# A change to a kernel

A Trainium2 kernel in Tile. Each change is traced through the code before it is run; then its result is given, and at the end why.

## The inputs

From the reference program:

~~~python
D_MODEL = 1024
BATCH = 1
SEQ = 512
DEPTH = 1
LRU_WIDTH = D_MODEL // 4
LRU_BLOCKS = 4
LRU_BLOCK_W = LRU_WIDTH // LRU_BLOCKS
LRU_CONV = 4
LRU_C = 8.0
GLA_HEADS = 4
GLA_DV = (D_MODEL // 4) // GLA_HEADS
GLA_DK = GLA_DV // 2
GLA_GATE_RANK = 16
GLA_TAU = 16.0
GLA_CHUNK = 64
MOBA_HEADS = 8
MOBA_DH = (D_MODEL // 2) // MOBA_HEADS
MOBA_BLOCK = 256
MOBA_TOPK = 3
MOBA_Q_CHUNK = 128
REL_BUCKETS = 32
REL_MAX_DIST = 128
D_FF = -(-8 * D_MODEL // (3 * 256)) * 256
GLA_QK_W = GLA_HEADS * GLA_DK
GLA_V_W = GLA_HEADS * GLA_DV
MOBA_W = MOBA_HEADS * MOBA_DH
D_MIX = LRU_WIDTH + GLA_V_W + MOBA_W
IN_SPLITS = (LRU_WIDTH, LRU_WIDTH, GLA_QK_W, GLA_QK_W, GLA_V_W, GLA_GATE_RANK, GLA_V_W, MOBA_W, MOBA_W, MOBA_W)
D_IN = sum(IN_SPLITS)
RMS_EPS = 1e-6
NEG_INF = -1e30
kernel_name = "hymba_rglru_gla_moba_sandwich"
_drawn_inputs = setup_inputs
def setup_inputs(seed: int = 0) -> dict:
    key = jax.random.key(seed)
    ks = jax.random.split(key, 24)
    f32 = jnp.float32
    L = DEPTH
    def nrm(k, shape, scale):
        return jax.random.normal(k, shape, f32) * scale
    u = jax.random.uniform(ks[12], (L, LRU_WIDTH), f32, 0.9, 0.999) ** (1.0 / LRU_C)
    return {
        'x': nrm(ks[0], (BATCH, SEQ, D_MODEL), 1.0),
        'pre_mix_norm': 1.0 + nrm(ks[1], (L, D_MODEL), 0.02),
        'post_mix_norm': 1.0 + nrm(ks[2], (L, D_MODEL), 0.02),
        'pre_ffn_norm': 1.0 + nrm(ks[3], (L, D_MODEL), 0.02),
        'post_ffn_norm': 1.0 + nrm(ks[4], (L, D_MODEL), 0.02),
        'w_in': nrm(ks[5], (L, D_MODEL, D_IN), D_MODEL ** -0.5),
        'w_out': nrm(ks[6], (L, D_MIX, D_MODEL), D_MIX ** -0.5),
        'lru_conv_w': nrm(ks[7], (L, LRU_CONV, LRU_WIDTH), LRU_CONV ** -0.5),
        'lru_conv_b': nrm(ks[8], (L, LRU_WIDTH), 0.01),
        'lru_wa': nrm(ks[9], (L, LRU_BLOCKS, LRU_BLOCK_W, LRU_BLOCK_W), LRU_BLOCK_W ** -0.5),
        'lru_ba': nrm(ks[10], (L, LRU_WIDTH), 0.01),
        'lru_wx': nrm(ks[11], (L, LRU_BLOCKS, LRU_BLOCK_W, LRU_BLOCK_W), LRU_BLOCK_W ** -0.5),
        'lru_bx': nrm(ks[13], (L, LRU_WIDTH), 0.01),
        'lru_lambda': jnp.log(u) - jnp.log1p(-u),
        'gla_gate_w2': nrm(ks[14], (L, GLA_GATE_RANK, GLA_QK_W), GLA_GATE_RANK ** -0.5),
        'gla_gate_b': nrm(ks[15], (L, GLA_QK_W), 0.01),
        'gla_norm': 1.0 + nrm(ks[16], (L, GLA_V_W), 0.02),
        'rel_bias': nrm(ks[17], (REL_BUCKETS, MOBA_HEADS), 0.2),
        'w_ffn_gate': nrm(ks[18], (L, D_MODEL, D_FF), D_MODEL ** -0.5),
        'w_ffn_up': nrm(ks[19], (L, D_MODEL, D_FF), D_MODEL ** -0.5),
        'w_ffn_down': nrm(ks[20], (L, D_FF, D_MODEL), D_FF ** -0.5),
    }
def setup_inputs(seed=0):
    import zlib
    import numpy as np
    out = dict(_drawn_inputs(seed))
    spreads = {}
    factors = {'post_mix_norm': 3.405,
     'pre_ffn_norm': 3.634,
     'post_ffn_norm': 17.602,
     'lru_ba': 64.0,
     'lru_bx': 64.0,
     'gla_gate_b': 8.0,
     'gla_norm': 4.248,
     'lru_conv_b': 4.052,
     'rel_bias': 3.23}
    for name, (base, spread) in spreads.items():
        noise = np.random.default_rng([zlib.crc32(name.encode()), seed]).standard_normal(out[name].shape)
        drawn = base * np.exp(spread * noise) if base else spread * noise
        out[name] = __import__('jax').numpy.asarray(drawn.astype(out[name].dtype))
    for name, factor in factors.items():
        out[name] = (out[name] * factor).astype(out[name].dtype)
    return out
~~~

## The kernel

This version passes the check below. Parts that the changes do not touch are left out, as marked.

~~~python
from contextlib import ExitStack
import numpy as np
import concourse.bass as bass
import concourse.tile as tile
from concourse import mybir
from concourse._compat import with_exitstack
from concourse.masks import make_identity
F32 = mybir.dt.float32
F32R = mybir.dt.float32r
AF = mybir.ActivationFunctionType
ALU = mybir.AluOpType
AX = mybir.AxisListType
PSUM = bass.MemoryType.PSUM
DRAM = bass.MemoryType.DRAM
S = 512
D = 1024
DC = D // 128
NT = S // 128
DFF = 2816
NF = DFF // 128
EPS = 1e-6
NEG = -1e30
HEADS = 8
BUCKETS = 32
REL_MAX = 128
ZW = 383
WARM = (19, 0)
LRU_D = 8.7
LRU_E = 1.6
GLA_D = 3.9
GLA_0 = 1.0
LATE_LO = True
LOADS = (1, 2, 2, 4)
START = "S0 R0 C00 C01 T01 D0 B1 R1 T00 H00 W1 L00 C11 C10 M00 H01 T11 L01 S2 T10 R2 H10 L10 H11 M01 M10 L11 M11 C20 T20 C21 W2 B3 T21 H20 R3 L20 M02 H21 M12 M20 C30 T30 H30 C31 L21 M21 M22 L30 T31 M30 H31 L31 M31 M32"
Z_D = 11.2
QK_D = 0.0
ENG = {mybir.EngineType.PE}
FINE_ATT = True
FINE_LRU = True
SM_D = 2.9
NEXT_D = 0.3
PT_D = 2.1
PT_0 = 3.2
KV_A = 4.2
KV_B = 0.0
ON_D = 1.8
GLR_D = 3.9
KET_D = 5.3
LRU_S = 2.9
LRU_0 = 4.3
QB = 1
QKB = 2
SPR_D = 0.3
def bucket_starts():
    n = np.arange(S)
    nf = np.maximum(n, 1).astype(np.float32)
    half = BUCKETS // 2
    large = half + (np.log(nf / np.float32(half)) / np.float32(np.log(REL_MAX / half))
                    * np.float32(BUCKETS - half)).astype(np.int32)
    b = np.where(n < half, n, np.minimum(large, BUCKETS - 1))
    return [int(np.searchsorted(b, i)) for i in range(BUCKETS)] + [S]
class Weave:
    def __init__(self):
        self.now = 0.0
        self.side = []
    def add(self, gen, delay=0.0):
        self.side.append([self.now + delay, gen, None])
# ... lines 68 to 81 left out
    def main(self, dur, fn):
        fn()
        self.now += dur
        self.run()
    def drain(self, idle=0.3):
        while self.side:
            self.now += idle
            self.run()
@with_exitstack
def tile_hybrid_layer(ctx: ExitStack, tc: tile.TileContext,
                      x, pre_mix_norm, post_mix_norm, pre_ffn_norm, post_ffn_norm, w_in, w_out,
                      conv_w, conv_b, wa, ba, wx, bx, lam, gate_w2, gate_b, gla_norm, rel_bias,
                      w_gate, w_up, w_down, out):
    nc = tc.nc
    V = nc.vector
    pool = lambda **k: ctx.enter_context(tc.tile_pool(**k))
    const = pool(name="const", bufs=1)
    wraw = pool(name="wraw", bufs=4)
    whl = pool(name="whl", bufs=4)
    small = pool(name="small", bufs=8)
    psum = pool(name="psum", bufs=4, space=PSUM)
    dram = pool(name="dram", bufs=1, space=DRAM)
    W = Weave()
    w_in, w_out, w_gate, w_up, w_down = (w[0] for w in (w_in, w_out, w_gate, w_up, w_down))
    def bank(tag):
        return psum.tile([128, 512], F32, name=tag, tag=tag)
    def split_psum(ph, hi, lo, scale=None):
        if scale is None:
            nc.scalar.activation(hi, ph, AF.Copy)
            V.tensor_tensor(out=lo, in0=ph, in1=hi.bitcast(F32), op=ALU.subtract)
        else:
            nc.scalar.activation(hi, ph, AF.Copy, scale=scale)
            V.scalar_tensor_tensor(out=lo, in0=ph, scalar=scale, in1=hi.bitcast(F32),
                                   op0=ALU.mult, op1=ALU.subtract)
    def split_sbuf(t, hi, lo, eng=None):
        nc.scalar.activation(hi, t, AF.Copy)
        (eng or V).tensor_tensor(out=lo, in0=t, in1=hi.bitcast(F32), op=ALU.subtract)
    def col_chunk(w, c0, nch, col, width):
        return w[c0 * 128:(c0 + nch) * 128, col:col + width].rearrange("(c p) n -> p c n", p=128)
    chunks = []
    def add(key, src, late=False):
        chunks.append((key, src, late))
    def add_cols(key, w, col, width=256, cuts=(4, 4)):
        c0 = 0
        for i, n in enumerate(cuts):
            add((key, i), col_chunk(w, c0, n, col, width))
            c0 += n
    GV_CUTS = (3, 3, 2)
    MV_CUTS = (2, 2, 2, 2)
    add_cols("gv", w_in, 768, 272, GV_CUTS)
    add_cols("lru_x", w_in, 0)
    add_cols("gqk", w_in, 512)
    add_cols("mq0", w_in, 1296)
    add_cols("mk0", w_in, 1808)
    add_cols("mv", w_in, 2320, 512, MV_CUTS)
    add_cols("mq1", w_in, 1552)
    add_cols("mk1", w_in, 2064)
    add_cols("lru_g", w_in, 256)
    add_cols("g_out", w_in, 1040)
    KORD = [4, 5, 0, 1, 2, 3, 6, 7]
    for i, k in enumerate(KORD):
        add(("wo", k), w_out[k * 128:(k + 1) * 128, :], i >= 4)
    for f in range(0, NF, 2):
        add_cols(("gate", f), w_gate, f * 128)
        add_cols(("up", f), w_up, f * 128)
    for f in range(NF):
        add(("down", f), w_down[f * 128:(f + 1) * 128, :])
    where = {c[0]: i for i, c in enumerate(chunks)}
    ready = {}
    state = dict(fine=True, load=0, split=0, ahead=0)
    late = {}
    def pump_load(n):
        while state["load"] < min(n, len(chunks)):
            key, src, _ = chunks[state["load"]]
            t = wraw.tile([128, 1024], F32, name="wraw")
            if len(src.shape) == 3:
                w = src.shape[1] * src.shape[2]
                dst = t[:, :w].rearrange("p (c n) -> p c n", c=src.shape[1])
            else:
                w = src.shape[1]
                dst = t[:, :w]
            nc.sync.dma_start(dst, src)
            ready[key] = (t, w, src.shape)
            state["load"] += 1
    def pump_split(n, eng=None):
        while state["split"] < min(n, len(chunks)):
            key, src, lt = chunks[state["split"]]
            if lt and "pool" not in late:
                break
            pump_load(state["split"] + 1)
            t, w, shp = ready[key]
            p = late["pool"] if lt else whl
            hi = p.tile([128, 1024], F32R, name="whi")
            lo = p.tile([128, 1024], F32R, name="wlo")
            for c in (slice(0, w // 2), slice(w // 2, w)) if state["fine"] else (slice(0, w),):
                split_sbuf(t[:, c], hi[:, c], lo[:, c], eng)
            if len(shp) == 3:
                hi, lo = (q[:, :w].rearrange("p (c n) -> p c n", c=shp[1]) for q in (hi, lo))
            ready[key] = (hi, lo)
            state["split"] += 1
    def get(key, ahead=None):
        i = where[key]
        ahead = state["ahead"] if ahead is None else ahead
        pump_split(i + 1)
        pump_load(i + 5)
        pump_split(i + 1 + ahead)
        return ready[key]
    mixp = tc.alloc_tile_pool(name="mixp", bufs=1, side="left")
    mixH = mixp.tile([128, 8, S], F32R, name="mixH")
    mixL = mixp.tile([128, 8, S], F32R, name="mixL")
    htp = tc.alloc_tile_pool(name="htp", bufs=1, side="left")
    hH = htp.tile([128, DC, S], F32R, name="hH")
    hL = htp.tile([128, DC, S], F32R, name="hL")
    sp = tc.alloc_tile_pool(name="startp", bufs=2, side="right")
    def rstd_of(ss, n, width):
        v = small.tile([128, 16], F32, name="rs")
        V.tensor_scalar(out=v[:, :n], in0=ss, scalar1=1.0 / width, scalar2=EPS, op0=ALU.mult, op1=ALU.add)
        o = small.tile([128, 16], F32, name="rstd")
        nc.gpsimd.tensor_tensor(out=o[:, :n], in0=v[:, :n], in1=mhalf[:, :n], op=ALU.pow)
        return o
    def square(t, pl, cs=slice(0, D)):
        junk = pl.tile([128, D], F32, name="nh")
        ss = small.tile([128, 1], F32, name="ss")
        nc.scalar.activation(junk[:, cs], xt[t][:, cs], AF.Square, accum_out=ss)
        return ss
    def transpose_half(t, h, dst_hi, dst_lo, half):
        p = bank("at")
        for c in range(4):
            cc = half * 4 + c
            nc.tensor.transpose(p[:, c * 128:(c + 1) * 128], h[:, cc * 128:(cc + 1) * 128], ident)
        pv = p.rearrange("p (c n) -> p c n", c=4)
        sl = (slice(None), slice(half * 4, half * 4 + 4), slice(t * 128, (t + 1) * 128))
        split_psum(pv, dst_hi[sl], dst_lo[sl])
    def post_norm(pl, po, xtile, g, dst=None):
        ss = small.tile([128, 2], F32, name="ss2")
        rs = small.tile([128, 2], F32, name="rs2")
        y = []
        for half in range(2):
            cs = slice(half * 512, (half + 1) * 512)
            junk = pl.tile([128, 512], F32, name="pj")
            nc.scalar.activation(junk, po[half], AF.Square, accum_out=ss[:, half:half + 1])
            if half == 0:
                V.tensor_scalar(out=ss[:, 0:1], in0=ss[:, 0:1], scalar1=EPS * D, scalar2=None, op0=ALU.add)
            else:
                V.tensor_scalar(out=rs[:, 0:1], in0=ss[:, 1:2], scalar1=ss[:, 0:1], scalar2=1.0 / D,
                                op0=ALU.add, op1=ALU.mult)
                nc.gpsimd.tensor_tensor(out=rs[:, 1:2], in0=rs[:, 0:1], in1=mhalf[:, :1], op=ALU.pow)
            yy = pl.tile([128, 512], F32, name="py")
            V.tensor_tensor(out=yy, in0=po[half], in1=g[:, cs], op=ALU.mult)
            y.append(yy)
        for half in range(2):
            cs = slice(half * 512, (half + 1) * 512)
            V.scalar_tensor_tensor(out=xtile[:, cs], in0=y[half], scalar=rs[:, 1:2], in1=xtile[:, cs],
                                   op0=ALU.mult, op1=ALU.add)
            if dst is not None:
                nc.sync.dma_start(dst[:, cs], xtile[:, cs])
    def mm3(ps, lh, ll, rh, rl, start, stop):
        nc.tensor.matmul(ps, lhsT=lh, rhs=rh, start=start, stop=False)
        nc.tensor.matmul(ps, lhsT=lh, rhs=rl, start=False, stop=False)
        nc.tensor.matmul(ps, lhsT=ll, rhs=rh, start=False, stop=stop)
    def unit_fm(ps, key, rh, rl, i, j, c, tok=slice(0, S)):
        hi, lo = get((key, i))
        cs = slice(j * 128, (j + 1) * 128)
        cc = 4 * i + c
        mm3(ps[j][:, tok], hi[:, c, cs], lo[:, c, cs], rh[:, cc, tok], rl[:, cc, tok], cc == 0, cc == DC - 1)
    def part_fm(ps, key, rh, rl, i, tok=slice(0, S), js=(0, 1)):
        for j in js:
            for c in range(4):
                W.main(0.645 * (tok.stop - tok.start) / S, lambda: unit_fm(ps, key, rh, rl, i, j, c, tok))
    def proj_fm(key):
        ps = [bank("mm") for _ in range(2)]
        for i in range(2):
            part_fm(ps, key, hH, hL, i)
        return ps
    def part_tm(o, key, width, cuts, t, i, late_lo=False):
        ts = slice(t * 128, (t + 1) * 128)
        c0 = sum(cuts[:i])
        def one(c, k):
            hi, lo = get((key, i))
            cc = c0 + c
            lhs, rhs = ((hH, hi), (hH, lo), (hL, hi))[k]
            nc.tensor.matmul(o, lhsT=lhs[:, cc, ts], rhs=rhs[:, c, :], start=cc == 0 and k == 0,
                             stop=cc == DC - 1 and k == 2)
        if late_lo:
            for k in range(3):
                for c in range(cuts[i]):
                    W.main(0.215 * width / S, lambda: one(c, k))
        else:
            for c in range(cuts[i]):
                def unit():
                    for k in range(3):
                        one(c, k)
                W.main(0.645 * width / S, unit)
    def proj_tm(key, width, cuts):
        ps = [bank("mm") for _ in range(NT)]
        for i in range(len(cuts)):
            for t in range(NT):
                part_tm(ps[t][:, :width], key, width, cuts, t, i)
        return ps
    HALVES = (slice(0, S // 2), slice(S // 2, S))
    xt = [sp.tile([128, D], F32, name=f"x{t}", bufs=1) for t in range(NT)]
    gsb = sp.tile([128, D], F32, name="gsb", bufs=1)
# ... lines 284 to 288 left out
    ident = const.tile([128, 128], F32)
    make_identity(nc, ident)
    mhalf = const.tile([128, 16], F32)
    nc.gpsimd.memset(mhalf, -0.5)
    NV = 19
    vcol = const.tile([128, NV], F32)
    vecs = {}
    def vec(name, j):
        c = vecs[name] + j
        return vcol[:, c:c + 1]
    pe_order = ctx.enter_context(tc.manual_schedule(engines=ENG))
    with tc.manual_schedule():
# ... lines 301 to 305 left out
        h = [sp.tile([128, D], F32, name=f"h{t}", bufs=1) for t in range(NT)]
        sums, rstd, tp, gv = {}, {}, {}, [bank("mm") for _ in range(NT)]
        def sq_act(t):
            sums[t] = square(t, sp)
        def sq_dve(t):
            junk = sp.tile([128, D], F32, name="nh")
            sums[t] = small.tile([128, 1], F32, name="ss")
            V.tensor_tensor_reduce(out=junk, in0=xt[t], in1=xt[t], op0=ALU.mult, op1=ALU.add,
                                   scale=1.0, scalar=0.0, accum_out=sums[t])
        def sq_both(t):
            a = square(t, sp, slice(0, D // 2))
            junk = sp.tile([128, D], F32, name="nh")
            b = small.tile([128, 1], F32, name="ss")
            cs = slice(D // 2, D)
            V.tensor_tensor_reduce(out=junk[:, cs], in0=xt[t][:, cs], in1=xt[t][:, cs], op0=ALU.mult, op1=ALU.add,
                                   scale=1.0, scalar=EPS * D, accum_out=b)
            sums[t] = (a, b)
        def rs(t):
            if isinstance(sums[t], tuple):
                a, b = sums[t]
                v = small.tile([128, 1], F32, name="ss")
                V.tensor_scalar(out=v, in0=a, scalar1=b, scalar2=1.0 / D, op0=ALU.add, op1=ALU.mult)
                rstd[t] = small.tile([128, 16], F32, name="rstd")
                nc.gpsimd.tensor_tensor(out=rstd[t][:, :1], in0=v, in1=mhalf[:, :1], op=ALU.pow)
            else:
                rstd[t] = rstd_of(sums[t], 1, D)
        def scale(t, half):
            cs = slice(half * 512, (half + 1) * 512)
            V.scalar_tensor_tensor(out=h[t][:, cs], in0=xt[t][:, cs], scalar=rstd[t][:, 0:1], in1=gsb[:, cs],
                                   op0=ALU.mult, op1=ALU.mult)
        def flip(t, half):
            p = tp[t, half] = bank("at")
            for c in range(4):
                cc = half * 4 + c
                nc.tensor.transpose(p[:, c * 128:(c + 1) * 128], h[t][:, cc * 128:(cc + 1) * 128], ident)
        def part(t, half):
            sl = (slice(None), slice(half * 4, half * 4 + 4), slice(t * 128, (t + 1) * 128))
            return tp[t, half].rearrange("p (c n) -> p c n", c=4), hH[sl], hL[sl]
        def hi(t, half):
            p, a, b = part(t, half)
            nc.scalar.activation(a, p, AF.Copy)
        def lo(t, half):
            p, a, b = part(t, half)
            V.tensor_tensor(out=b, in0=p, in1=a.bitcast(F32), op=ALU.subtract)
        def wsplit(i, eng):
            pump_split(i + 1, eng)
        def mm(t, i):
            part_tm(gv[t][:, :272], "gv", 272, GV_CUTS, t, i, LATE_LO)
        ops = dict(B=sq_both, S=sq_act, Q=sq_dve, R=rs, C=scale, T=flip, H=hi, L=lo, M=mm,
                   W=lambda i: wsplit(i, nc.gpsimd), D=lambda i: wsplit(i, V))
        for step in START.split():
            ops[step[0]](*(int(c) for c in step[1:]))
        state["ahead"] = 2
        state["fine"] = FINE_LRU
    sp.release()
    qkp = tc.alloc_tile_pool(name="qkp", bufs=1, side="right")
    kz = [qkp.tile([128, 2, S], F32R, name=f"kz{j}") for j in range(2)]
    vrow = const.tile([NV, 128], F32)
    r = 0
    for name, src, n in (("conv_w", conv_w, 8), ("conv_b", conv_b, 2), ("ba", ba, 2), ("bx", bx, 2),
                         ("lam", lam, 2), ("gate_b", gate_b, 1), ("gla_norm", gla_norm, 2)):
        if name == "conv_w":
            src = src[0].rearrange("w (a b) -> (w a) b", b=128)
        else:
            src = src.rearrange("o (a b) -> (o a) b", b=128)
        nc.sync.dma_start(vrow[r:r + n, :], src)
        vecs[name] = r
        r += n
    bdw = {}
    for nm, w in (("wa", wa), ("wx", wx)):
        t = htp.tile([128, 2, 128], F32, name=f"bd_{nm}")
        V.memset(t, 0.0)
        for half in range(2):
            nc.sync.dma_start(t[half * 64:(half + 1) * 64, :, half * 64:(half + 1) * 64],
                                w[0].rearrange("(j e) i o -> e i j o", e=2)[half])
        bdw[nm] = t
    gw2 = htp.tile([16, 128], F32, name="gw2")
    nc.sync.dma_start(gw2, gate_w2[0])
    pv = bank("at")
    nc.tensor.transpose(pv[:, :NV], vrow, ident[:NV, :NV])
    V.tensor_copy(vcol, pv[:, :NV])
    gp = tc.alloc_tile_pool(name="gp", bufs=1, side="right")
    def tg(shape=(128, S)):
        t = gp.tile([128, S + 3], F32, name="g", tag="g", bufs=10)
        if len(shape) == 3:
            return t[:, :shape[1] * shape[2]].rearrange("p (a b) -> p a b", a=shape[1])
        return t[:shape[0], :shape[1]]
    lamv = vcol[:, vecs["lam"]:vecs["lam"] + 2]
    sc = htp.tile([128, 16], F32, name="sc")
    e, z, z2, acc, m, w8, w4 = (sc[:, 2 * i:2 * i + 2] for i in range(7))
    lru_h = []
    ket = gp.tile([128, NT, 2, 128], F32, name="ket")
    vtok = gp.tile([128, NT, 256], F32, name="vtok")
    glr = gp.tile([128, NT, 16], F32, name="glr")
    rmask = htp.tile([128, 8, 64], F32, name="rmask")
    amask = htp.tile([128, 128], F32, name="amask")
    def softplus_lam():
        V.tensor_scalar(out=z, in0=lamv, scalar1=-1.0, scalar2=None, op0=ALU.mult)
        V.tensor_scalar(out=m, in0=z, scalar1=0.0, scalar2=None, op0=ALU.max)
        V.tensor_tensor(out=z, in0=lamv, in1=z, op=ALU.max)
        nc.scalar.activation(e, z, AF.Exp, scale=-1.0)
        V.tensor_scalar(out=z, in0=e, scalar1=2.0, scalar2=None, op0=ALU.add)
        V.reciprocal(z, z)
        V.tensor_tensor(out=z, in0=z, in1=e, op=ALU.mult)
        V.tensor_tensor(out=z2, in0=z, in1=z, op=ALU.mult)
        V.tensor_scalar(out=acc, in0=z2, scalar1=1.0 / 15, scalar2=1.0 / 13, op0=ALU.mult, op1=ALU.add)
        for d in (11, 9, 7, 5, 3, 1):
            V.tensor_tensor(out=acc, in0=acc, in1=z2, op=ALU.mult)
            V.tensor_scalar(out=acc, in0=acc, scalar1=1.0 / d, scalar2=None, op0=ALU.add)
        V.tensor_tensor(out=acc, in0=acc, in1=z, op=ALU.mult)
        V.scalar_tensor_tensor(out=m, in0=acc, scalar=2.0, in1=m, op0=ALU.mult, op1=ALU.add)
        V.tensor_scalar(out=w8, in0=m, scalar1=-8.0, scalar2=None, op0=ALU.mult)
        V.tensor_scalar(out=w4, in0=m, scalar1=4.0, scalar2=None, op0=ALU.mult)
    def lru_gen(ps):
        xcs, rs, us, las, lts = [], [], [], [], []
# ... lines 421 to 453 left out
        for j in range(2):
# ... lines 455 to 458 left out
            hh = mixp.tile([128, S], F32, name=f"lruh{j}")
# ... lines 460 to 463 left out
    def gla_gen():
# ... lines 465 to 474 left out
        V.tensor_scalar(out=gm, in0=pz, scalar1=vec("gate_b", 0), scalar2=0.0, op0=ALU.add, op1=ALU.min)
        nc.scalar.activation(ga, ga, AF.Exp, scale=-1.0)
        nc.scalar.activation(ga, ga, AF.Ln, bias=1.0)
        V.tensor_tensor(out=gm, in0=gm, in1=ga, op=ALU.subtract)
        V.tensor_tensor_scan(out=cum, data0=rmask.rearrange("p a b -> p (a b)"), data1=gm, initial=0.0,
                             op0=ALU.mult, op1=ALU.add)
# ... lines 481 to 484 left out
        V.tensor_tensor(out=e3.rearrange("p (a b) -> p a b", b=64),
                        in0=cum3[:, :, 63:64].to_broadcast([128, 8, 64]), in1=cum3, op=ALU.subtract)
# ... lines 487 to 489 left out
        ps = got["gqk"]
        qd, kd, ke = tg(), tg(), tg()
        V.tensor_tensor(out=ke, in0=ps[1], in1=e3, op=ALU.mult)
        V.scalar_tensor_tensor(out=qd, in0=ps[0], scalar=32.0 ** -0.5, in1=e1, op0=ALU.mult, op1=ALU.mult)
        V.tensor_tensor(out=kd, in0=ps[1], in1=e2, op=ALU.mult)
        qdz = gp.tile([128, NT, 4, 128], F32, name="qdz")
# ... lines 496 to 505 left out
        stt = gp.tile([128, 8, 256], F32, name="stt")
# ... lines 507 to 524 left out
        on = gp.tile([128, NT, 256], F32, name="on")
        for t in range(NT):
# ... lines 527 to 546 left out
            sq = gp.tile([128, 256], F32, name="sq", bufs=2)
            nc.scalar.activation(sq, po[:, :256], AF.Square)
            ss = small.tile([128, 4], F32, name="ss4")
# ... lines 550 to 556 left out
        for j in range(2):
# ... lines 558 to 560 left out
            y = mixp.tile([128, S], F32, name=f"ygla{j}")
# ... lines 562 to 573 left out
    relT = htp.tile([HEADS, BUCKETS], F32, name="relT")
    nc.sync.dma_start(relT, rel_bias.rearrange("b h -> h b"))
    rel31 = htp.tile([128, HEADS], F32, name="rel31")
# ... lines 577 to 579 left out
    brev = htp.tile([HEADS, ZW], F32, name="brev")
    nc.gpsimd.memset(brev[:, 256:ZW], -NEG)
    for b in range(BUCKETS):
        lo, hi = starts[b], min(starts[b + 1], 256)
# ... lines 584 to 586 left out
    bscr = dram.tile([HEADS, 128, ZW], F32, name="bscr")
    nc.gpsimd.dma_start(bscr, brev[:, None, :].to_broadcast([HEADS, 128, ZW]))
    def half(e):
        return slice(64 * e, 64 * e + 64)
    def cross_gen(dst, srcs):
        for e in range(2):
            nc.sync.dma_start(dst[half(1 - e), e, :].bitcast(F32), srcs[e].bitcast(F32))
        yield 0.0, 0.0
    def evac_q(ps):
        o = []
        for j in range(2):
            qs = qkp.tile([128, 2, S], F32R, name="qs", bufs=QKB)
            lo = qkp.tile([128, S], F32R, name="ql", bufs=QB)
# ... lines 600 to 607 left out
    def evac_k(ps):
        o = []
        for j in range(2):
            ks = qkp.tile([128, 2, S], F32R, name="ks", bufs=QKB)
            for e in range(2):
                nc.scalar.activation(ks[half(e), e, :], ps[j][half(e), :], AF.Copy)
            for e in range(2):
                V.tensor_tensor(out=kz[j][half(e), e, :], in0=ps[j][half(e), :],
                                in1=ks[half(e), e, :].bitcast(F32), op=ALU.subtract)
            W.add(cross_gen(ks, [ks[half(e), e, :] for e in range(2)]), SPR_D)
            o.append((ks, kz[j]))
        return o
# ... lines 620 to 633 left out
    ap = tc.alloc_tile_pool(name="ap", bufs=1, side="right")
    v2 = ap.tile([128, NT, HEADS, 128], F32R, name="v2")
# ... lines 636 to 638 left out
    def load_trev(h):
        t = ap.tile([128, S], F32, name="trev", bufs=2)
        nc.gpsimd.tensor_copy(t[:, 0:256], rel31[:, h:h + 1].to_broadcast([128, 256]))
        nc.gpsimd.dma_start(t[:, 256:512], bass.AP(tensor=bscr.tensor, offset=bscr.offset + h * 128 * ZW + 127,
                                                   ap=[[ZW - 1, 128], [1, 256]]))
        trev[h] = t
    cur = {}
    done = set()
    def att_gen(h):
# ... lines 648 to 655 left out
        T = trev.pop(h)
        P = []
        rsum = small.tile([128, 4], F32, name="rsum")
        rr = small.tile([128, 4], F32, name="rr")
        for t in range(NT):
# ... lines 661 to 665 left out
            pt = ap.tile([128, n], F32, name=f"P{t}", bufs=2)
            mx = small.tile([128, 1], F32, name="mx")
# ... lines 668 to 676 left out
        po = bank("at")
        prev = None
        def av(kt, hi, lo):
            n = S - 128 * kt
            o = po[:, kt * 128:]
            nc.tensor.matmul(o, lhsT=v2[:, kt, h, :], rhs=hi[:, :n], start=kt == 0, stop=False)
            nc.tensor.matmul(o, lhsT=v2[:, kt, h, :], rhs=lo[:, :n], start=False, stop=kt == NT - 1)
            return 2 * n / 2400.0
        for kt in range(NT):
# ... lines 686 to 690 left out
            hi = ap.tile([128, S], F32R, name="ph", bufs=3)
            lo = ap.tile([128, S], F32R, name="pl", bufs=3)
# ... lines 693 to 696 left out
            prev = (kt, hi, lo)
            yield d, PT_D if kt else PT_0
        d = av(*prev)
        if e == 0:
            cur["yt"] = ap.tile([128, S], F32, name="yt", bufs=2)
        yt = cur["yt"]
        ol = ap.tile([64, S], F32, name="ol", bufs=1)
        nc.scalar.activation(ol, po[64:128, :], AF.Copy)
        V.tensor_tensor(out=yt[es, :], in0=po[0:64, :], in1=ol, op=ALU.add)
        if e == 1:
            split_sbuf(yt, mixH[:, 4 + h // 2, :], mixL[:, 4 + h // 2, :])
        done.add(h)
        yield d, 0.0
    def set_qk():
        qk[1] = list(zip(q1, k1))
        yield 0.0, 0.0
    load_trev(0)
    state["fine"] = FINE_ATT
    W.add(att_gen(0), 0.5)
    q1 = evac_q(proj_fm("mq1"))
    k1 = evac_k(proj_fm("mk1"))
    W.add(set_qk(), SPR_D + 0.5)
    def gate_mix(ps, func, other, j0):
        for j in range(2):
            gl = ap.tile([128, S], F32, name="gl", bufs=1)
            nc.scalar.activation(gl, ps[j], func)
            V.tensor_tensor(out=gl, in0=gl, in1=other[j], op=ALU.mult)
            split_sbuf(gl, mixH[:, j0 + j, :], mixL[:, j0 + j, :])
    gate_mix(proj_fm("lru_g"), AF.Gelu_apprx_tanh, lru_h, 0)
    gate_mix(proj_fm("g_out"), AF.Silu, ygla, 2)
    htp.release()
    late["pool"] = tc.alloc_tile_pool(name="wlate", bufs=4, side="left")
    po = {}
    def wo_unit(t, i):
        k = KORD[i]
        while k >= 4 and not {2 * (k - 4), 2 * (k - 4) + 1} <= done:
            W.now += 0.3
            W.run()
        ts = slice(t * 128, (t + 1) * 128)
        hi, lo = get(("wo", k))
        for half in range(2):
            cs = slice(half * 512, (half + 1) * 512)
            W.main(0.645, lambda: mm3(po[t][half], mixH[:, k, ts], mixL[:, k, ts], hi[:, cs], lo[:, cs],
                                      i == 0, i == 7))
    for t in range(2):
        po[t] = [bank("mm"), bank("mm")]
        for i in range(6):
            wo_unit(t, i)
    W.drain()
    ap.release()
    qkp.release()
    gains = tc.alloc_tile_pool(name="gains", bufs=2, side="right")
    g2 = gains.tile([128, D], F32, name="gain")
    nc.sync.dma_start(g2, post_mix_norm.broadcast_to([128, D]))
    xres = tc.alloc_tile_pool(name="xres", bufs=1, side="right")
    xt = []
    for t in range(NT):
        a = xres.tile([128, D], F32, name=f"xr{t}")
        nc.sync.dma_start(a, x[0, t * 128:(t + 1) * 128])
        xt.append(a)
    h2p = tc.alloc_tile_pool(name="h2p", bufs=1, side="right")
    h2H = h2p.tile([128, DC, S], F32R, name="h2H")
    h2L = h2p.tile([128, DC, S], F32R, name="h2L")
    np_ = tc.alloc_tile_pool(name="np", bufs=2, side="right")
    g3 = gains.tile([128, D], F32, name="gain")
    nc.sync.dma_start(g3, pre_ffn_norm.broadcast_to([128, D]))
    hn = {}
    def tr(t):
        for half in range(2):
            transpose_half(t, hn[t], h2H, h2L, half)
    def norms(t):
        post_norm(np_, po[t], xt[t], g2)
        rs = rstd_of(square(t, np_), 1, D)
        hn[t] = np_.tile([128, D], F32, name="hn")
        V.scalar_tensor_tensor(out=hn[t], in0=xt[t], scalar=rs[:, 0:1], in1=g3, op0=ALU.mult, op1=ALU.mult)
    for t in range(2):
        for i in range(6, 8):
            wo_unit(t, i)
        norms(t)
    for t in range(2, NT):
        po[t] = [bank("mm"), bank("mm")]
        for i in range(8):
            if i == 4 and t == 2:
                tr(0)
            if i == 7 and t == 2:
                tr(1)
            if i == 7 and t == 3:
                tr(2)
            wo_unit(t, i)
        norms(t)
    pss0 = {nm: [bank(tag), bank(tag)] for nm, tag in (("gate", "mm"), ("up", "at"))}
    for tok in HALVES:
        for nm in ("gate", "up"):
            for i in range(2):
                if tok is HALVES[0] and nm == "up" and i == 1:
                    tr(NT - 1)
                part_fm(pss0[nm], (nm, 0), h2H, h2L, i, tok)
    np_.release()
    late["pool"].release()
    mixp.release()
    state["fine"] = False
    g4 = gains.tile([128, D], F32, name="gain")
    nc.sync.dma_start(g4, post_ffn_norm.broadcast_to([128, D]))
    atp = tc.alloc_tile_pool(name="atp", bufs=1, side="left")
    aH = atp.tile([128, NF, S], F32R, name="aH")
    aL = atp.tile([128, NF, S], F32R, name="aL")
    fp = tc.alloc_tile_pool(name="fp", bufs=2, side="left")
    for f in range(0, NF, 2):
        pss = pss0
        if f:
            pss = {nm: [bank(tag), bank(tag)] for nm, tag in (("gate", "mm"), ("up", "at"))}
            for nm in ("gate", "up"):
                for i in range(2):
                    part_fm(pss[nm], (nm, f), h2H, h2L, i)
        for j in range(2):
            sg = fp.tile([128, S], F32, name="sg")
            nc.scalar.activation(sg, pss["gate"][j], AF.Silu)
            V.tensor_tensor(out=sg, in0=pss["up"][j], in1=sg, op=ALU.mult)
            split_sbuf(sg, aH[:, f + j, :], aL[:, f + j, :])
    fp.release()
    h2p.release()
    op = tc.alloc_tile_pool(name="op", bufs=2, side="right")
    po = [[bank(tg_), bank(tg_)] for tg_ in ("mm", "mm", "at", "at")]
    LAST = 4
    def down(f, t, halves=(0, 1)):
        hi, lo = get(("down", f))
        ts = slice(t * 128, (t + 1) * 128)
        for half in halves:
            cs = slice(half * 512, (half + 1) * 512)
            mm3(po[t][half], aH[:, f, ts], aL[:, f, ts], hi[:, cs], lo[:, cs], f == 0, f == NF - 1)
    for f in range(NF - LAST):
        for t in range(NT):
            down(f, t)
    for t in range(NT):
        for fs in ((NF - LAST, NF - 1), (NF - 1, NF)) if t == 0 else ((NF - LAST, NF),):
            for half in range(2):
                for f in range(*fs):
                    down(f, t, (half,))
        post_norm(op, po[t], xt[t], g4, out[0, t * 128:(t + 1) * 128])
    op.release()
    xres.release()
    gains.release()
    atp.release()
_INS = ['x', 'pre_mix_norm', 'post_mix_norm', 'pre_ffn_norm', 'post_ffn_norm', 'w_in', 'w_out',
        'lru_conv_w', 'lru_conv_b', 'lru_wa', 'lru_ba', 'lru_wx', 'lru_bx', 'lru_lambda',
        'gla_gate_w2', 'gla_gate_b', 'gla_norm', 'rel_bias', 'w_ffn_gate', 'w_ffn_up', 'w_ffn_down']
_OUTS = [((1, 512, 1024), 'float32')]
def kernel(**inputs):
    import concourse.bacc as _bacc
    from concourse.bass_utils import run_bass_kernel_spmd as _run
    nc = _bacc.Bacc("TRN2", target_bir_lowering=False, num_devices=1)
    arrays, args = {}, []
    for name in _INS:
        a = np.ascontiguousarray(inputs[name])
        arrays[f"in_{name}_dram"] = a
        args.append(nc.dram_tensor(f"in_{name}_dram", a.shape, mybir.dt.from_np(a.dtype),
                                   kind="ExternalInput").ap())
    for i, (shape, dtype) in enumerate(_OUTS):
        args.append(nc.dram_tensor(f"out_{i}_dram", shape, mybir.dt.from_np(np.dtype(dtype)),
                                   kind="ExternalOutput").ap())
    with tile.TileContext(nc) as tc:
        tile_hybrid_layer(tc, *args)
    r = _run(nc, [arrays], core_ids=[0])
    return r.results[0]["out_0_dram"]
~~~

## The check

Each version is built for the chip and then run in the instruction-level simulator with its race detector on. The run must end, and the outputs must be finite and agree with the reference within bounds. A version can fail by a data race, a semaphore race, a deadlock, NaN or inf, wrong values, a read of memory that it has not written, or a refusal by the build. The simulator fills memory that was never written with NaN and refuses most reads of bytes that still belong to an earlier tile. Tile gives a tile its slot at its first write; tiles of one tag take their slots in the order in which the code first writes them, while other ready work may be reordered; a deadlock over slots is found when the kernel is built. The race detector takes semaphore waits and drains, with what follows from them, as order. Queue order serves between TensorE's matmuls and transposes, except in the row-tile case below; on another engine it does not order a compute instruction's write after an earlier compute instruction's read, whatever the distance. It also counts as data races, when nothing orders them, two engines on one PSUM bank and 32-partition quadrant, reads included; two matmuls from different row tiles of one tiling mode into one bank and quadrant; and two Pool instructions in which different Q7 cores both read or both write the same 16 partitions, the cores being counted from each operand's start partition. A wait on an engine's compute instruction covers its earlier compute instructions. Most reads of SBUF or PSUM bytes last written under another tensor's name are refused, padding included.

## Change 1, to the kernel above

~~~diff
--- before.py
+++ after.py
@@ -141,11 +141,8 @@
     KORD = [4, 5, 0, 1, 2, 3, 6, 7]
     for i, k in enumerate(KORD):
         add(("wo", k), w_out[k * 128:(k + 1) * 128, :], i >= 4)
-    for f in range(0, NF, 2):
-        add_cols(("gate", f), w_gate, f * 128)
-        add_cols(("up", f), w_up, f * 128)
-    for f in range(NF):
-        add(("down", f), w_down[f * 128:(f + 1) * 128, :])
+    add_cols(("gate", 0), w_gate, 0)
+    add_cols(("up", 0), w_up, 0)
     where = {c[0]: i for i, c in enumerate(chunks)}
     ready = {}
     state = dict(fine=True, load=0, split=0, ahead=0)
@@ -204,7 +201,7 @@
         ss = small.tile([128, 1], F32, name="ss")
         nc.scalar.activation(junk[:, cs], xt[t][:, cs], AF.Square, accum_out=ss)
         return ss
-    def transpose_half(t, h, dst_hi, dst_lo, half):
+    def transpose_half(t, h, dst_hi, dst_lo, dst, half):
         p = bank("at")
         for c in range(4):
             cc = half * 4 + c
@@ -212,13 +209,14 @@
         pv = p.rearrange("p (c n) -> p c n", c=4)
         sl = (slice(None), slice(half * 4, half * 4 + 4), slice(t * 128, (t + 1) * 128))
         split_psum(pv, dst_hi[sl], dst_lo[sl])
-    def post_norm(pl, po, xtile, g, dst=None):
+        nc.scalar.activation(dst[sl], pv, AF.Copy)
+    def post_norm(pl, po, xtile, g, dst=None, junk_of=None):
         ss = small.tile([128, 2], F32, name="ss2")
         rs = small.tile([128, 2], F32, name="rs2")
         y = []
         for half in range(2):
             cs = slice(half * 512, (half + 1) * 512)
-            junk = pl.tile([128, 512], F32, name="pj")
+            junk = junk_of() if junk_of else pl.tile([128, 512], F32, name="pj")
             nc.scalar.activation(junk, po[half], AF.Square, accum_out=ss[:, half:half + 1])
             if half == 0:
                 V.tensor_scalar(out=ss[:, 0:1], in0=ss[:, 0:1], scalar1=EPS * D, scalar2=None, op0=ALU.add)
@@ -360,7 +358,7 @@
     sp.release()
     qkp = tc.alloc_tile_pool(name="qkp", bufs=1, side="right")
     kz = [qkp.tile([128, 2, S], F32R, name=f"kz{j}") for j in range(2)]
-    vrow = const.tile([NV, 128], F32)
+    vrow = htp.tile([NV, 128], F32, name="vrow")
     r = 0
     for name, src, n in (("conv_w", conv_w, 8), ("conv_b", conv_b, 2), ("ba", ba, 2), ("bx", bx, 2),
                          ("lam", lam, 2), ("gate_b", gate_b, 1), ("gla_norm", gla_norm, 2)):
@@ -745,29 +743,34 @@
     W.drain()
     ap.release()
     qkp.release()
+    h2p = tc.alloc_tile_pool(name="h2p", bufs=1, side="right")
+    h2H = h2p.tile([128, DC, S], F32R, name="h2H")
+    h2L = h2p.tile([128, DC, S], F32R, name="h2L")
+    h2fp = tc.alloc_tile_pool(name="h2fp", bufs=1, side="right")
+    h2f = h2fp.tile([128, DC, S], F32, name="h2f")
     gains = tc.alloc_tile_pool(name="gains", bufs=2, side="right")
     g2 = gains.tile([128, D], F32, name="gain")
     nc.sync.dma_start(g2, post_mix_norm.broadcast_to([128, D]))
     xres = tc.alloc_tile_pool(name="xres", bufs=1, side="right")
+    x1d = dram.tile([S, D], F32, name="x1d")
     xt = []
     for t in range(NT):
         a = xres.tile([128, D], F32, name=f"xr{t}")
         nc.sync.dma_start(a, x[0, t * 128:(t + 1) * 128])
         xt.append(a)
-    h2p = tc.alloc_tile_pool(name="h2p", bufs=1, side="right")
-    h2H = h2p.tile([128, DC, S], F32R, name="h2H")
-    h2L = h2p.tile([128, DC, S], F32R, name="h2L")
     np_ = tc.alloc_tile_pool(name="np", bufs=2, side="right")
     g3 = gains.tile([128, D], F32, name="gain")
     nc.sync.dma_start(g3, pre_ffn_norm.broadcast_to([128, D]))
     hn = {}
     def tr(t):
         for half in range(2):
-            transpose_half(t, hn[t], h2H, h2L, half)
+            transpose_half(t, hn[t], h2H, h2L, h2f, half)
     def norms(t):
-        post_norm(np_, po[t], xt[t], g2)
-        rs = rstd_of(square(t, np_), 1, D)
+        post_norm(np_, po[t], xt[t], g2, x1d[t * 128:(t + 1) * 128], lambda: bank("at"))
         hn[t] = np_.tile([128, D], F32, name="hn")
+        ss = small.tile([128, 1], F32, name="ss")
+        nc.scalar.activation(hn[t], xt[t], AF.Square, accum_out=ss)
+        rs = rstd_of(ss, 1, D)
         V.scalar_tensor_tensor(out=hn[t], in0=xt[t], scalar=rs[:, 0:1], in1=g3, op0=ALU.mult, op1=ALU.mult)
     for t in range(2):
         for i in range(6, 8):
@@ -784,6 +787,67 @@
                 tr(2)
             wo_unit(t, i)
         norms(t)
+    late["pool"].release()
+    mixp.release()
+    ringp = tc.alloc_tile_pool(name="ringp", bufs=2, side="left")
+    rawp = tc.alloc_tile_pool(name="rawp", bufs=2, side="left")
+    sump = tc.alloc_tile_pool(name="sump", bufs=3, side="left")
+    ttp = tc.alloc_tile_pool(name="ttp", bufs=1, side="left")
+    tH = ttp.tile([128, 3, 4, 256], F32R, name="tH")
+    tL = ttp.tile([128, 3, 4, 256], F32R, name="tL")
+    BLK = {"A11": (0, 0), "A12": (1, 0), "A21": (0, 1), "A22": (1, 1)}
+    LORD = ("A11", "A12", "A21", "A22")
+    UORD = ("A11", "A12", "S2", "S1", "S3", "S4", "A22")
+    NP = NF // 2 - 1
+    NU = NP * len(UORD)
+    RING = 6
+    src, unit = {}, {}
+    def load_blk(q, name):
+        if q >= NP:
+            return
+        r = 4 * q + LORD.index(name)
+        k, j = BLK[name]
+        t = (wraw if r % RING < 4 else rawp).tile([128, 1024], F32, name="wraw")
+        t = t.rearrange("p (m c n) -> p m c n", m=2, c=4)
+        col = (2 * (q + 1) + j) * 128
+        for m, w in enumerate((w_gate, w_up)):
+            nc.sync.dma_start(t[:, m], w[k * 512:(k + 1) * 512, col:col + 128].rearrange("(c p) n -> p c n", p=128))
+        src[q, name] = t
+    SUMS = {"S1": ("A21", "A22", ALU.add), "S2": ("S1", "A11", ALU.subtract),
+            "S3": ("A11", "A21", ALU.subtract), "S4": ("A12", "S2", ALU.subtract)}
+    def sum_blk(q, name):
+        a, b, op = SUMS[name]
+        t = sump.tile([128, 1024], F32, name="sum").rearrange("p (m c n) -> p m c n", m=2, c=4)
+        V.tensor_tensor(out=t, in0=src[q, a], in1=src[q, b], op=op)
+        src[q, name] = t
+    def sums(u):
+        q, i = divmod(u, len(UORD))
+        if q >= NP:
+            return
+        if i == 0:
+            load_blk(q + 1, "A11")
+            load_blk(q + 1, "A12")
+        for name in {1: ("S1",), 2: ("S2",), 4: ("S3",), 5: ("S4",)}.get(i, ()):
+            sum_blk(q, name)
+        if i == 4:
+            load_blk(q + 1, "A21")
+        if i == 5:
+            load_blk(q + 1, "A22")
+    def unit_hi(u):
+        if u >= NU:
+            return
+        p = ringp if u % RING < 2 else whl
+        hi, lo = (p.tile([128, 1024], F32R, name=n).rearrange("p (m c n) -> p m c n", m=2, c=4)
+                  for n in ("whi", "wlo"))
+        q, i = divmod(u, len(UORD))
+        nc.scalar.activation(hi, src[q, UORD[i]], AF.Copy)
+        unit[u] = (hi, lo)
+    def unit_lo(u):
+        if u >= NU:
+            return
+        q, i = divmod(u, len(UORD))
+        hi, lo = unit[u]
+        V.tensor_tensor(out=lo, in0=src[q, UORD[i]], in1=hi.bitcast(F32), op=ALU.subtract)
     pss0 = {nm: [bank(tag), bank(tag)] for nm, tag in (("gate", "mm"), ("up", "at"))}
     for tok in HALVES:
         for nm in ("gate", "up"):
@@ -791,42 +855,148 @@
                 if tok is HALVES[0] and nm == "up" and i == 1:
                     tr(NT - 1)
                 part_fm(pss0[nm], (nm, 0), h2H, h2L, i, tok)
-    np_.release()
-    late["pool"].release()
-    mixp.release()
+        if tok is HALVES[0]:
+            np_.release()
+            xres.release()
+            gains.release()
+            atp = tc.alloc_tile_pool(name="atp", bufs=1, side="left")
+            aF = atp.tile([128, NF, S], F32, name="aF")
+            for name in LORD:
+                load_blk(0, name)
+            for u in range(2):
+                sums(u)
+                unit_hi(u)
+                unit_lo(u)
+            B11, B12, B21, B22 = (h2f[:, 4 * k:4 * k + 4, tk] for k in range(2) for tk in HALVES)
+            T1, T2, T3, T4 = B12, B22, B11, B21
+            tsub = lambda o, a, b: V.tensor_tensor(out=o, in0=a, in1=b, op=ALU.subtract)
+            tsub(T1, B12, B11)
+            tsub(T2, B22, T1)
+            split_sbuf(T2, tH[:, 1], tL[:, 1])
+            split_sbuf(T1, tH[:, 0], tL[:, 0])
+            tsub(T3, T2, B11)
+            split_sbuf(T3, tH[:, 2], tL[:, 2])
+            tsub(T4, B21, T2)
+    t4 = (slice(None), slice(0, 4), HALVES[1])
+    split_sbuf(T4, h2H[t4], h2L[t4])
+    h2fp.release()
+    fp = tc.alloc_tile_pool(name="fp", bufs=3, side="left")
+    def gated(f, gate, up):
+        sg = fp.tile([128, 2, S], F32, name="gu")[:, 0]
+        nc.scalar.activation(sg, gate, AF.Silu)
+        V.tensor_tensor(out=aF[:, f], in0=up, in1=sg, op=ALU.mult)
+    for j in range(2):
+        gated(j, pss0["gate"][j], pss0["up"][j])
     state["fine"] = False
-    g4 = gains.tile([128, D], F32, name="gain")
-    nc.sync.dma_start(g4, post_ffn_norm.broadcast_to([128, D]))
-    atp = tc.alloc_tile_pool(name="atp", bufs=1, side="left")
-    aH = atp.tile([128, NF, S], F32R, name="aH")
-    aL = atp.tile([128, NF, S], F32R, name="aL")
-    fp = tc.alloc_tile_pool(name="fp", bufs=2, side="left")
-    for f in range(0, NF, 2):
-        pss = pss0
-        if f:
-            pss = {nm: [bank(tag), bank(tag)] for nm, tag in (("gate", "mm"), ("up", "at"))}
-            for nm in ("gate", "up"):
-                for i in range(2):
-                    part_fm(pss[nm], (nm, f), h2H, h2L, i)
-        for j in range(2):
-            sg = fp.tile([128, S], F32, name="sg")
-            nc.scalar.activation(sg, pss["gate"][j], AF.Silu)
-            V.tensor_tensor(out=sg, in0=pss["up"][j], in1=sg, op=ALU.mult)
-            split_sbuf(sg, aH[:, f + j, :], aL[:, f + j, :])
+    for u in range(2, 5):
+        sums(u)
+        unit_hi(u)
+        unit_lo(u)
+    sums(5)
+    def states(k, tok):
+        sl = (slice(None), slice(4 * k, 4 * k + 4), HALVES[tok])
+        return h2H[sl], h2L[sl]
+    RHS = {"A11": states(0, 0), "A12": states(1, 0), "S2": (tH[:, 1], tL[:, 1]), "S1": (tH[:, 0], tL[:, 0]),
+           "S3": (tH[:, 2], tL[:, 2]), "S4": states(1, 1), "A22": states(0, 1)}
+    def product(o, u, first):
+        hi, lo = unit[u]
+        rh, rl = RHS[UORD[u % len(UORD)]]
+        for m in range(2):
+            ps = o[:, m * 256:(m + 1) * 256]
+            for c in range(4):
+                for k, (a, b) in enumerate(((hi, rh), (hi, rl), (lo, rh))):
+                    nc.tensor.matmul(ps, lhsT=a[:, m, c], rhs=b[:, c], start=first and m == c == k == 0,
+                                     stop=c == 3 and k == 2, skip_group_check=True)
+    cur = {}
+    def pair(t):
+        return t.rearrange("p (m n) -> p m n", m=2)
+    def copied(o):
+        t = fp.tile([128, 512], F32, name="cp")
+        nc.scalar.activation(t, o, AF.Copy)
+        return pair(t)
+    def plus(o, a, b):
+        V.tensor_tensor(out=o, in0=pair(a), in1=b, op=ALU.add)
+    def post(u):
+        q, i = divmod(u, len(UORD))
+        if q < 0:
+            return
+        c = cur[q]
+        f = 2 * (q + 1)
+        h0, h1 = HALVES
+        if i == 0:
+            c["p1"] = copied(c["A"])
+        elif i == 1:
+            c["g1"] = fp.tile([128, 2, S], F32, name="gu")
+            plus(c["g1"][:, :, h0], c["B"], c["p1"])
+        elif i == 2:
+            c["u2"] = copied(c["A"])
+        elif i == 3:
+            c["p5"] = copied(c["D"])
+        elif i == 4:
+            c["g2"] = fp.tile([128, 2, S], F32, name="gu")
+            plus(c["g2"][:, :, h1], c["A"], c["p5"])
+        elif i == 5:
+            plus(c["g1"][:, :, h1], c["D"], c["u2"])
+            for g, h in ((c["g2"], h1), (c["g1"], slice(0, S))):
+                nc.scalar.activation(g[:, 0, h], g[:, 0, h], AF.Silu)
+            V.tensor_tensor(out=aF[:, f], in0=c["g1"][:, 0], in1=c["g1"][:, 1], op=ALU.mult)
+            V.tensor_tensor(out=aF[:, f + 1, h1], in0=c["g2"][:, 0, h1], in1=c["g2"][:, 1, h1], op=ALU.mult)
+        else:
+            g = c["g2"][:, 0, h0]
+            nc.scalar.activation(g, c["A"][:, h0], AF.Silu)
+            V.tensor_tensor(out=aF[:, f + 1, h0], in0=c["A"][:, h1], in1=g, op=ALU.mult)
+    DOWN0 = len(chunks)
+    for f in range(NF):
+        add(("down", f), w_down[f * 128:(f + 1) * 128, :])
+        where["down", f] = DOWN0 + f
+    asp = {}
+    def split_a(n):
+        while len(asp) < min(n, NF):
+            f = len(asp)
+            hi, lo = (ringp.tile([128, 1024], F32R, name=m).rearrange("p (a n) -> p a n", a=2)
+                      for m in ("whi", "wlo"))
+            split_sbuf(aF[:, f:f + 2], hi, lo)
+            for j in range(2):
+                asp[f + j] = (hi[:, j], lo[:, j])
+    with tc.manual_schedule():
+        for u in range(NU):
+            q, i = divmod(u, len(UORD))
+            if i == 0:
+                cur[q] = dict(A=bank("mm"), B=bank("at"), D=bank("mm"))
+            product(cur[q]["ABADADA"[i]], u, i in (0, 1, 3))
+            post(u - 1)
+            sums(u + 6)
+            unit_hi(u + 5)
+            unit_lo(u + 4 if u else 4 + NU)
+            if u in (NU - 5, NU - 4, NU - 1):
+                pump_load(state["split"] + 4)
+                pump_split(state["split"] + 1)
+            if u == NU - 2:
+                split_a(2)
+        post(NU - 1)
     fp.release()
     h2p.release()
+    xres = tc.alloc_tile_pool(name="xres2", bufs=1, side="right")
+    g4 = xres.tile([128, D], F32, name="gain4")
     op = tc.alloc_tile_pool(name="op", bufs=2, side="right")
-    po = [[bank(tg_), bank(tg_)] for tg_ in ("mm", "mm", "at", "at")]
+    po = [[bank(tg_), bank(tg_)] for tg_ in ("mm", "at", "at", "mm")]
     LAST = 4
     def down(f, t, halves=(0, 1)):
         hi, lo = get(("down", f))
+        split_a(f + 3)
+        ah, al = asp[f]
         ts = slice(t * 128, (t + 1) * 128)
         for half in halves:
             cs = slice(half * 512, (half + 1) * 512)
-            mm3(po[t][half], aH[:, f, ts], aL[:, f, ts], hi[:, cs], lo[:, cs], f == 0, f == NF - 1)
+            mm3(po[t][half], ah[:, ts], al[:, ts], hi[:, cs], lo[:, cs], f == 0, f == NF - 1)
     for f in range(NF - LAST):
         for t in range(NT):
             down(f, t)
+        if f == 4:
+            nc.sync.dma_start(g4, post_ffn_norm.broadcast_to([128, D]))
+            for t in range(NT):
+                xt[t] = xres.tile([128, D], F32, name=f"xs{t}")
+                nc.sync.dma_start(xt[t], x1d[t * 128:(t + 1) * 128])
     for t in range(NT):
         for fs in ((NF - LAST, NF - 1), (NF - 1, NF)) if t == 0 else ((NF - LAST, NF),):
             for half in range(2):
@@ -835,8 +1005,11 @@
         post_norm(op, po[t], xt[t], g4, out[0, t * 128:(t + 1) * 128])
     op.release()
     xres.release()
-    gains.release()
     atp.release()
+    ttp.release()
+    sump.release()
+    rawp.release()
+    ringp.release()
 _INS = ['x', 'pre_mix_norm', 'post_mix_norm', 'pre_ffn_norm', 'post_ffn_norm', 'w_in', 'w_out',
         'lru_conv_w', 'lru_conv_b', 'lru_wa', 'lru_ba', 'lru_wx', 'lru_bx', 'lru_lambda',
         'gla_gate_w2', 'gla_gate_b', 'gla_norm', 'rel_bias', 'w_ffn_gate', 'w_ffn_up', 'w_ffn_down']
~~~

### Trace

1. Hunks in order.
   - The chunk list stops at gate/up 0.
   - `transpose_half` gains a third evacuation, into `h2f`.
   - `post_norm` may take its junk from an `at` bank.
   - `vrow` moves to `htp`.
   - `h2p`, `h2fp` and DRAM `x1d` are new or moved, and `norms` squares into `hn`.
   - New pools: `ringp` (2), `rawp` (2), `sump` (3), `ttp` (1). New helpers: `load_blk`, `sum_blk`, `sums`, `unit_hi`, `unit_lo`.
   - The T blocks are formed in `h2f`. The up/gate loop becomes seven products per pair under `tc.manual_schedule()`, with `post` on ScalarE/VectorE.
   - `split_a` shares the tags of `ringp`. The residual is reloaded from `x1d`. The releases at the tail change.

2. Is the algebra right? `BLK` gives (k, j), so A12 is k=1 of output block 0. The T lines run in place.
   - T1 = B12−B11, T2 = B22−T1, T3 = T2−B11 = B22−B12, T4 = B21−T2.
   - Bank A holds A11·B11, then +S2·T2, then +S3·T3, then +A22·T4. B holds A12·B21. D holds S1·T1, then +S4·B22.
   - `post` builds C11 = p1+B, C22 = A (after S3)+p5, C12 = D+u2 and C21 = A at the end. These are the Winograd identities, with T4's sign turned to match.

3. Does T4 overwrite states still wanted? `split_sbuf(T4, h2H[t4], h2L[t4])` comes after both token halves of `part_fm`. RHS "A22" is `states(0, 1)`, the same slice, and B12 itself is no longer needed. Tile orders the write after the matmul reads.

4. PSUM bits. `start=first and m == c == k == 0` clears the bank once, at m=0. The m=1 columns find clear bits and overwrite, the disjoint-column idiom the Trainium skill allows in its PSUM page. Later products on A and D have `first` false and add. The copies between them, such as `copied(c["A"])` in `post(0)` at u=1, precede product 2 in code, and Tile orders them. Shapes: `a[:, m, c]` is [128,128], `b[:, c]` is [128,256], and the output is half a bank.

5. Bank tags. A and D take `mm` and B takes `at`, four slots each. A pair takes two `mm`, so two pairs fit. The junk in `post_norm` takes an `at` bank, written and dropped at once.

6. Space at the product loop, in bytes per partition.
   - wraw 16384, whl 32768, ringp 16384, rawp 8192, sump 12288, ttp 24576, aF 45056, fp 3×(4096+2048)=18432, h2p 32768. The sum is 206848.
   - The printed const tiles add 652, and `small` adds up to about 2800 if padded to 32 bytes. The result is about 210300 against about 212800.
   - The `wo` phase: 49152 (wraw, whl), mixp 40960, wlate 32768, h2p 32768, h2f 16384, gains 8192, xres 16384, np 12288, in all 208896. With the same 3468 it makes 212364. This is tight but under, and moving `vrow` out of const saves the 512 that would matter. Padding is not fully visible, so a little doubt stays.

7. Raw slots. r=0..3 use `wraw`, r=4,5 `rawp`, r=6..9 `wraw`.
   - r=6 is loaded in `sums(4)`, after S3, the last reader of A11, and takes that slot. r=7 follows S4, the last reader of A12.
   - r=9 at u=1 needs A22 of pair 0, read by `unit_hi(6)` at u=1 and `unit_lo(6)` at u=2. Only the sync queue waits there. VectorE before `unit_lo(6)` needs r=6 and r=7, which stand earlier on that queue. No cycle.

8. Unit ring. `unit_hi(u+5)` at trip u reuses the slot of unit u−1, whose product was issued in the previous trip. Units 0 and 1 are in `ringp`, while whl still holds the four chunks gate/up 0. Units 2..4 come after those are read. This works out.

9. `sump` has 3 slots for S1, S2, S3, S4 of each pair. Pair 0: S1 (`sums(1)`), S2 (`sums(2)`), then `unit_lo(2)` and `unit_lo(3)`, then S3 (`sums(4)`), then S4 in `sums(5)`. S1's last reader is `unit_lo(3)`, which stands before `sums(5)`, so S4 gets its slot. `unit_lo(5)` at u=1 frees S4.

10. Does pair 1 keep that distance? Inside the loop the order is `sums(u + 6)`, `unit_hi(u + 5)`, `unit_lo(u + 4 ...)`.
    - u=2: `sums(8)` writes S1, slot 1 of 3. Then hi(7), lo(6).
    - u=3: `sums(9)` writes S2, slot 2. Then hi(8), lo(7).
    - u=4: `sums(10)` makes nothing. hi(9) reads S2, lo(8).
    - u=5: `sums(11)` writes S3, slot 3. hi(10) reads S1, and lo(9) reads S2.
    - u=6: `sums(12)`, i=5, must write S4.

    All three slots are held at u=6. S2 is an operand of S4 itself (`"S4": ("A12", "S2", ALU.subtract)`). S3 is unit 11, whose `unit_hi(11)` and `unit_lo(11)` come later. S1 is unit 10, and its last reader is `unit_lo(10)`, issued at u=6 after `sums(12)`.

11. Can anything let `unit_lo(10)` go first? `sum_blk` and `unit_lo` both use `V.tensor_tensor`, so they sit on one engine. The loop is inside `with tc.manual_schedule():` without an engine list, unlike the PE-only one, so VectorE keeps code order. S4's first write waits for a slot that only an instruction behind it on the same queue can free. Without the manual block the scheduler could have hoisted `unit_lo(10)`. The pre-loop pass of pair 0 escaped only because lo was run at once with hi.

12. Remaining places. `x1d` is written per half in `post_norm` and read back whole at f=4, with rows covered for all t. `aF` is fully written: f=0,1 by `gated`, and the rest by `post`. `split_a` draws `ringp` tiles of 2×512. The `down` accumulation pattern is unchanged. None of these fails sooner.

13. Ranking. The slot cycle at u=6 does not depend on timing and is met while the kernel is scheduled. The tight SBUF total in step 6 is the only rival at the build, and it adds up to under the limit. Values would be right if the kernel ran. The forecast is a build that stops with a deadlock over the three `sum` slots.

Verdict before the run: it deadlocks (chance of passing: 10 in 100).

### Result

The version deadlocked.

~~~text
DeadlockException: Deadlock detected!
Tile wraw_3153 (needed by I-3154, InstDMACopy from kernel.py::814) is waiting for a slot of tag 'wraw' (without tag= or offset=, a tile's tag is its name) of pool 'rawp' (bufs=2); all of that tag's slots are held by wraw_2770, wraw_3115.
Tile sum_3151 (needed by I-3152, InstTensorTensor from kernel.py::821) is waiting for a slot of tag 'sum' (without tag= or offset=, a tile's tag is its name) of pool 'sump' (bufs=3); all of that tag's slots are held by sum_3019, sum_3051, sum_3113.
If the tiles on a line above must be live at the same time, raise bufs= for their tag or give some of them another tag.
  line 1030, in kernel: with tile.TileContext(nc) as tc:
~~~

## Trying a fix

Steps 10 and 11 found it: sum_3151 is S4 of pair 1, its three holders S1, S2 and S3. The rawp wait of wraw_3153, A22 of pair 2, is a consequence: S4 must first read A12. `unit_lo(10)` must precede `sums(12)` on VectorE.

~~~diff
--- before.py
+++ after.py
@@ -966,7 +966,7 @@
             product(cur[q]["ABADADA"[i]], u, i in (0, 1, 3))
             post(u - 1)
+            unit_lo(u + 4 if u else 4 + NU)
             sums(u + 6)
             unit_hi(u + 5)
-            unit_lo(u + 4 if u else 4 + NU)
             if u in (NU - 5, NU - 4, NU - 1):
                 pump_load(state["split"] + 4)
~~~

Trip u's low part needs only the high part issued in trip u-1, so the move is legal. At u=6 S1 is released before S4, and S4 then frees the raw slot; three sums suffice in every pair. Later raw, unit and bank slots recount without a cycle, including the `down` handover. The remaining doubt is the 212364 of about 212800 bytes in step 6, a race in untested code, and accuracy of the seven-product form. Chance of passing: 85 in 100.

The patched version passed the check.

The run confirms that placing `unit_lo` before `sums` lets the whole kernel build and pass, so the recounted later slots and the space total hold; it was not run on a chip. The patch cures the fault and keeps three `sum` slots. It gives up one freedom: a sum whose operands are ready now stands on VectorE behind a low part that may still wait for ScalarE. No other printed place needs the same mend.

## Why change 1 failed

Deciding rule, from the code and the message: in a fixed order, a tile's first write cannot wait for a slot whose release stands behind it on its own engine. Before the change, `split_sbuf` wrote each high and low part together as its chunk was split, and `tc.manual_schedule(engines=ENG)` fixed only TensorE's order in the gate/up loop, so VectorE's work there was not pinned.

On a chip. The build stops while the instructions are being ordered, so no program exists and nothing reaches a chip.

The trace in hindsight. The forecast was right. Steps 10 and 11 decided it: the three holders, S4's need and the later `unit_lo(10)` all recount correctly.

Step 11 is false where it says that pair 0 "escaped only because lo was run at once with hi". With lo one trip later, `unit_lo(3)` would run at u=4, still before `sums(5)`. In the written order, what kept pair 0 clear is that `sums` was not issued two units ahead of lo and before it; besides, its pre-loop pass stands outside the full `with tc.manual_schedule():`, so VectorE was not pinned there. The remark that the scheduler "could have hoisted" `unit_lo(10)` was not run.

Step 7 stopped at r=9 and so missed r=11, the `rawp` line. The doubt about space in step 6 is settled by the patched version, whose pools are the same.

To carry over. When a software-pipelined loop under a manual schedule makes tiles some units ahead of the instruction that last reads them, list for each pool the live holders at each new first write. Check that at least one slot can come free without the new write: the readers that still hold it must not stand behind that write on its engine, nor wait for it through another engine. Do this in the steady loop as well as in the prologue, where the distance differs.
